# A change to a kernel

A Trainium2 kernel in raw Bass. Each change is traced through the code before it is run; then its result is given, and at the end why.

## The inputs

From the reference program:

~~~python
D_MODEL = 1024
BATCH = 1
SEQ = 512
DEPTH = 1
DEC_BATCH = 8
DEC_SEQ = 16
PAST_LEN = 512
CHUNK = 64
Q_BLOCK = 128
A_HEADS = 4
A_DH = D_MODEL // 16
A_DV = 2 * A_DH
A_WIDTH = A_HEADS * A_DV
G_HEADS = 4
G_DK = D_MODEL // 16
G_DV = D_MODEL // 8
G_WIDTH = G_HEADS * G_DV
G_RANK = 16
G_TAU = 16.0
MIX_WIDTH = A_WIDTH + G_WIDTH
SPLIT_SIZES = (A_HEADS * 2 * A_DH, A_HEADS * 2 * A_DH, A_WIDTH, G_HEADS * G_DK, G_HEADS * G_DK, G_WIDTH, G_RANK, G_WIDTH)
IN_WIDTH = 3088
N_GROUPS = 4
EXPERTS_PER_GROUP = 8
N_EXPERTS = N_GROUPS * EXPERTS_PER_GROUP
TOP_K_INNER = 2
D_EXPERT = D_MODEL // 4
EPS = 1e-6
kernel_name = 'hymba_diffattn_gla_hmoe_stream_step'
_drawn_inputs = setup_inputs
def setup_inputs(seed: int = 0) -> dict:
    key = jax.random.key(seed)
    ks = jax.random.split(key, 26)
    f32 = jnp.float32
    def nrm(k, shape, scale):
        return jax.random.normal(k, shape, f32) * scale
    def gain(k, shape):
        return 1.0 + 0.02 * jax.random.normal(k, shape, f32)
    return {
        'x_prompt': nrm(ks[0], (BATCH, SEQ, D_MODEL), 1.0),
        'x_sample': nrm(ks[1], (DEC_BATCH, DEC_SEQ, D_MODEL), 1.0),
        'cache_k': nrm(ks[2], (DEPTH, DEC_BATCH, PAST_LEN, A_HEADS, 2, A_DH), 1.0),
        'cache_v': nrm(ks[3], (DEPTH, DEC_BATCH, PAST_LEN, A_HEADS, A_DV), 1.0),
        'state_gla': nrm(ks[4], (DEPTH, DEC_BATCH, G_HEADS, G_DK, G_DV), 1.0),
        'norm1_gain': gain(ks[5], (DEPTH, D_MODEL)),
        'w_in': nrm(ks[6], (DEPTH, D_MODEL, IN_WIDTH), D_MODEL ** -0.5),
        'a_q_gain': gain(ks[7], (DEPTH, A_DH)),
        'a_k_gain': gain(ks[8], (DEPTH, A_DH)),
        'lambda_q1': nrm(ks[9], (DEPTH, A_DH), 0.1),
        'lambda_k1': nrm(ks[10], (DEPTH, A_DH), 0.1),
        'lambda_q2': nrm(ks[11], (DEPTH, A_DH), 0.1),
        'lambda_k2': nrm(ks[12], (DEPTH, A_DH), 0.1),
        'a_out_gain': gain(ks[13], (DEPTH, A_DV)),
        'w_a2': nrm(ks[14], (DEPTH, G_RANK, G_HEADS * G_DK), G_RANK ** -0.5),
        'b_a': nrm(ks[15], (DEPTH, G_HEADS * G_DK), 0.1),
        'g_out_gain': gain(ks[16], (DEPTH, G_DV)),
        'w_out': nrm(ks[17], (DEPTH, MIX_WIDTH, D_MODEL), MIX_WIDTH ** -0.5),
        'norm2_gain': gain(ks[18], (DEPTH, D_MODEL)),
        'w_group': nrm(ks[19], (DEPTH, D_MODEL, N_GROUPS), D_MODEL ** -0.5),
        'b_group': nrm(ks[20], (DEPTH, N_GROUPS), 0.01),
        'w_erouter': nrm(ks[21], (DEPTH, D_MODEL, N_EXPERTS), D_MODEL ** -0.5),
        'b_erouter': nrm(ks[22], (DEPTH, N_EXPERTS), 0.01),
        'w_gate': nrm(ks[23], (DEPTH, N_EXPERTS, D_MODEL, D_EXPERT), D_MODEL ** -0.5),
        'w_up': nrm(ks[24], (DEPTH, N_EXPERTS, D_MODEL, D_EXPERT), D_MODEL ** -0.5),
        'w_down': nrm(ks[25], (DEPTH, N_EXPERTS, D_EXPERT, D_MODEL), D_EXPERT ** -0.5),
    }
def setup_inputs(seed=0):
    import zlib
    import numpy as np
    out = dict(_drawn_inputs(seed))
    spreads = {}
    factors = {'a_q_gain': 2.796,
     'a_k_gain': 2.78,
     'lambda_q1': 2.744,
     'lambda_k1': 6.165,
     'b_group': 4.62,
     'b_erouter': 5.695}
    for name, (base, spread) in spreads.items():
        noise = np.random.default_rng([zlib.crc32(name.encode()), seed]).standard_normal(out[name].shape)
        drawn = base * np.exp(spread * noise) if base else spread * noise
        out[name] = __import__('jax').numpy.asarray(drawn.astype(out[name].dtype))
    for name, factor in factors.items():
        out[name] = (out[name] * factor).astype(out[name].dtype)
    return out
~~~

## The kernel

This version passes the check below. Parts that the changes do not touch are left out, as marked.

~~~python
from contextlib import ExitStack
import concourse.bass as bass
from concourse import mybir
F32 = mybir.dt.float32
F32R = mybir.dt.float32r
I32 = mybir.dt.int32
U32 = mybir.dt.uint32
ALU = mybir.AluOpType
ACT = mybir.ActivationFunctionType
AX = mybir.AxisListType
P = 128
D = 1024
DC = D // P
NT = 5
NP = 4
CHUNK = 64
NB = 8
Q = 16
PAST = 512
H = 4
DH = 64
DV = 128
RANK = 16
EPS = 1e-6
LAM_INIT = 0.8 - 0.6 * 1.0
NG = 4
EPG = 8
NE = NG * EPG
FE = 256
CAP = 64
PAIRS = NE // 2
ROUNDS = NT * P // CAP
SLOTS = NE * CAP
GU_W = DC * 2 * FE
DN_W = 2 * D
EXP_W = GU_W + DN_W
CW = NT * 512
NEG = -1e30
C_G, C_GV, C_GR, C_K, C_Q, C_V = range(6)
def build(nc, x, cache_kt, cache_v, state, w_main, w_ga, w_a2b, w_out, cols, k_gain, lam, w_r, b_r,
          w_gu, w_dn, y_out, k_out, v_out, sp_out, ss_out, hn_dram, ye_dram):
    ctx = ExitStack()
    with ctx:
        def sb(name, shape, dt=F32):
            return ctx.enter_context(nc.sbuf_tensor(name, shape, dt))
        def sem(name):
            return ctx.enter_context(nc.semaphore(name))
        bank = [ctx.enter_context(nc.psum_tensor(f"bank{i}", [P, 512], F32)) for i in range(8)]
        X = sb("X", [P, NT, D])
        def overlay(name, words):
            with nc.sbuf_tensor(f"{name}_r", [P, words], F32R) as r:
                pass
            return r, sb(name, [P, words])
        Zpad_r, Zpad = overlay("Zpad", EXP_W - 2 * CW + 6 * CW)
        hbuf_r, hbuf = overlay("hbuf", DC * NT * P)
        W_r, W = overlay("W", 8192)
        G_r, G = overlay("G", 8192)
        R0_r, R0 = overlay("R0", EXP_W)
        Z0 = EXP_W - 2 * CW
        def z(c, i, a=0, b=512):
            o = Z0 + c * CW + i * 512
            return Zpad[:, o + a:o + b]
        def zall(c):
            return Zpad[:, Z0 + c * CW:Z0 + (c + 1) * CW]
        ident = sb("ident", [P, P])
        tri64 = sb("tri64", [P, P])
# ... lines 67 to 72 stand in the diff
        desc = sb("desc", [P, EPG])
        thr = sb("thr", [P, ROUNDS - 1])
        tok_i = sb("tok_i", [P, NT], I32)
        tok = sb("tok", [P, NT])
        bmask = sb("bmask", [P, NB])
        C0 = sb("C0", [P, H * Q])
        C1 = sb("C1", [P, H * Q])
        Cm = sb("Cm", [P, H * Q])
        Cb = sb("Cb", [P, 2, P])
        mA = sb("mA", [P, P])
        mB = sb("mB", [P, CHUNK])
        epsc = sb("epsc", [P, 1])
        colt = sb("colt", [P, 2 * DC + 3])
        g1, g2 = colt[:, 0:DC], colt[:, DC:2 * DC]
        qg, ag, gg = colt[:, 16:17], colt[:, 17:18], colt[:, 18:19]
        ag8 = sb("ag8", [P, 1])
        kg = sb("kg", [P, DH])
        wr = sb("wr", [P, DC, NG + NE])
        br = sb("br", [P, NG + NE])
        ssx = sb("ssx", [P, NT])
        stdx = sb("stdx", [P, NT])
        rx = sb("rx", [P, NT])
        sskq = sb("sskq", [P, 2, NT, 8])
        rkq = sb("rkq", [P, 2, NT, 8])
        lsum = sb("lsum", [P, 2])
        lexp = sb("lexp", [P, 2])
        nlam = sb("nlam", [P, 1])
        em = sb("em", [P, 2, 16])
        gl = sb("gl", [P, 2, 16])
        sso = sb("sso", [P, NT, 8])
        ro = sb("ro", [P, NT, 8])
        junk = sb("junk", [P, DV])
        mx = sb("mx", [P, 2, 2])
        nm = sb("nm", [P, 2, 2])
        es = sb("es", [P, 2, 2])
        ri = sb("ri", [P, 2, 2])
        ss2 = sb("ss2", [P, NT])
        st2 = sb("st2", [P, NT])
        r2 = sb("r2", [P, NT])
        ovf = sb("ovf", [P, 1], I32)
        idx = sb("idx", [P, PAIRS + 1], I32)
        tk = sb("tk", [P, 2, 2, NT])
        dst = sb("dst", [P, PAIRS + 1], I32)
        wk = sb("wk", [P, 2, NT])
        cur = sb("cur", [P, 1])
        hT = G[:, 1024:1024 + DC * NT * P].rearrange("p (c i t) -> p c i t", c=DC, i=NT)
        hL = G_r[:, 1024:1024 + DC * NT * P].rearrange("p (c i t) -> p c i t", c=DC, i=NT)
        hH = hbuf_r[:, :].rearrange("p (c i t) -> p c i t", c=DC, i=NT)
        qT = hbuf[:, 0:H * NT * P].rearrange("p (h t) -> p h t", h=H)
        kT = hbuf[:, H * NT * P:].rearrange("p (h t) -> p h t", h=H)
        mixT = hbuf[:, :].rearrange("p (c t) -> p c t", c=DC)
        xn = [Zpad[:, Z0 + C_Q * CW + k * D:Z0 + C_Q * CW + (k + 1) * D] for k in range(2)]
        xjunk = Zpad[:, Z0 + C_V * CW:Z0 + C_V * CW + D]
# ... lines 126 to 150 left out
        kz = G[:, 6144:8192].rearrange("p (b n) -> p b n", b=NB)
        AT = R0[:, 0:2560].rearrange("p (i h e t) -> p i h e t", i=NT, h=2, e=2)
        qz = R0[:, 2560:4608].rearrange("p (h b t) -> p h b t", h=2, b=NB)
        S = R0[:, 4864:5120].rearrange("p (h v) -> p h v", h=2)
        tmpS = [R0[:, 5120 + k * 512:5632 + k * 512].rearrange("p (b h v) -> p b h v", b=2, h=2) for k in range(2)]
        NER = 3
        E = [[G[:, (2 * k + m) * 512:(2 * k + m + 1) * 512] for m in range(2)] for k in range(NER)]
        PT = [G[:, 3072 + k * 640:3712 + k * 640] for k in range(2)]
        enew = G[:, 4352:5376].rearrange("p (b t) -> p b t", b=NB)
        qbd = G[:, 5376:6400].rearrange("p (b h m q) -> p b h m q", b=NB, h=H, m=2)
        NKV = 5
        Kc = [r.rearrange("p (h t) -> p h t", h=H) for r in
              (W[:, 0:2048], W[:, 4096:6144], R0[:, 0:2048], Zpad[:, 0:2048], R0[:, 4096:6144])]
        Vc = [r.rearrange("p (j n) -> p j n", j=4) for r in
              (W[:, 2048:4096], W[:, 6144:8192], R0[:, 2048:4096], Zpad[:, 2048:4096], Zpad[:, 4096:6144])]
        wo = W[:, :].rearrange("p (c n) -> p c n", c=DC)
        WO_ORDER = (0, 4, 2, 6)
        woL = W_r[:, :].rearrange("p (c n) -> p c n", c=DC)
        KR0 = Z0 + C_K * CW
        woH = {0: [(0, 3 * 512, Zpad_r[:, KR0:KR0 + 3 * 512]), (3 * 512, 512, G_r[:, 11 * 512:12 * 512])],
               4: [(0, 2 * D, R0_r[:, 4 * D:6 * D])], 2: [(0, 2 * D, R0_r[:, 0:2 * D])],
               6: [(0, 2 * D, R0_r[:, 2 * D:4 * D])]}
        def wo_high_of(c0, o):
            for a, n, place in woH[c0]:
                if a <= o < a + n:
                    return place[:, o - a:o - a + 512]
        mixH = G_r[:, 0:DC * NT * P].rearrange("p (c t) -> p c t", c=DC)
        mixL = hbuf_r[:, :].rearrange("p (c t) -> p c t", c=DC)
        hn = [G[:, 6144 + k * D:6144 + (k + 1) * D] for k in range(2)]
        GR0 = Z0 + C_GR * CW
        h2T = [Zpad[:, GR0 + k * D:GR0 + (k + 1) * D].rearrange("p (c t) -> p c t", c=DC) for k in range(2)]
        at = [GR0 + 2048]
        def tmp(n):
            at[0] += n
            assert at[0] <= GR0 + CW
            return Zpad[:, at[0] - n:at[0]]
        NL = NG + NE
        Lg = tmp(NT * NL).rearrange("p (i n) -> p i n", i=NT)
        at[0] = GR0
        gmax = tmp(NT)
        ge = tmp(NT * NG).rearrange("p (i g) -> p i g", i=NT)
        gs = tmp(NT)
        goh = tmp(NT * NG).rearrange("p (i g) -> p i g", i=NT)
        gm2 = tmp(NT)
        egs = tmp(NT * NE).rearrange("p (i g e) -> p i g e", i=NT, g=NG)
        esel = [tmp(NT * EPG).rearrange("p (i e) -> p i e", i=NT) for _ in range(2)]
        oh = [tmp(NT * EPG).rearrange("p (i e) -> p i e", i=NT) for _ in range(2)]
        mk = tmp(2 * NT).rearrange("p (k i) -> p k i", k=2)
        mk2 = tmp(NT)
# ... lines 200 to 206 stand in the diff
        loc = tmp(2 * NT).rearrange("p (k i) -> p k i", k=2)
        qk = tmp(2 * NT).rearrange("p (k i) -> p k i", k=2)
        cmpr = tmp(2 * NT * (ROUNDS - 1)).rearrange("p (m j) -> p m j", m=2 * NT)
        mprod = tmp(2 * NT * NE).rearrange("p (k n) -> p k n", k=2)
        Mp = tmp(4 * NT * PAIRS).rearrange("p (a k i n) -> p a k i n", a=2, k=2, i=NT)
        rmask = tmp(2 * NT).rearrange("p (k i) -> p k i", k=2)
        none = tmp(2 * (PAIRS + 1))
        cnt = tmp(1)
# ... lines 215 to 222 stand in the diff
        gu4 = hbuf[:, D:D + GU_W].rearrange("p (c n) -> p c n", c=DC)
        dn4 = G[:, EXP_W:EXP_W + DN_W].rearrange("p (f n) -> p f n", f=2)
        NXS = 2
        xs = [W[:, k * D:(k + 1) * D] for k in range(NXS)]
        xsT = [W[:, (2 + k) * D:(3 + k) * D].rearrange("p (c s) -> p c s", c=DC) for k in range(2)]
        ysb = [W[:, (4 + k) * D:(5 + k) * D] for k in range(2)]
        sil = [W[:, (6 + k) * D:(6 + k) * D + FE] for k in range(2)]
        hs = [W[:, (6 + k) * D + 256:(6 + k) * D + 256 + FE] for k in range(2)]
        hTs = [W[:, (6 + k) * D + 512:(6 + k) * D + 768].rearrange("p (f s) -> p f s", f=2) for k in range(2)]
        NYG = 3
        yg = [R0[:, k * 2 * D:(k + 1) * 2 * D] for k in range(NYG)]
        ld_x = [sem(f"ld_x{i}") for i in range(NT)]
        ld_cols = sem("ld_cols")
        ld_small = sem("ld_small")
        ld_win = [sem(f"ld_win{k}") for k in range(2)]
        ld_state = sem("ld_state")
        ld_k = [sem(f"ld_k{k}") for k in range(NKV)]
        ld_v = [sem(f"ld_v{k}") for k in range(NKV)]
        woH_ready = sem("woH_ready")
        woL_ready = sem("woL_ready")
        mixH_ready = sem("mixH_ready")
        mixL_ready = sem("mixL_ready")
        ld_gu = [sem(f"ld_gu{k}") for k in range(4)]
        ld_dn = [sem(f"ld_dn{k}") for k in range(4)]
        pool_step = sem("pool_step")
        pool_seen = sem("pool_seen")
        consts = sem("consts")
        dve_step = sem("dve_step")
        act_step = sem("act_step")
        ssq1 = sem("ssq1")
        std1 = sem("std1")
        rstd1 = sem("rstd1")
        xn_ready = sem("xn_ready")
# ... lines 256 to 261 stand in the diff
        pre_done = sem("pre_done")
        gabs_ready = sem("gabs_ready")
        gln_ready = sem("gln_ready")
        la_ready = sem("la_ready")
        lam_mid = sem("lam_mid")
        lam_exp = sem("lam_exp")
        hH_ready = sem("hH_ready")
        hL_ready = sem("hL_ready")
        wH_ready = sem("wH_ready")
        wL_ready = sem("wL_ready")
        half_done = sem("half_done")
        proj_done = sem("proj_done")
        z_free = sem("z_free")
        kqss_ready = sem("kqss_ready")
        kqstd = sem("kqstd")
        k_ready = sem("k_ready")
        q_ready = sem("q_ready")
        b_done = sem("b_done")
        b_ready = sem("b_ready")
        dec_in = sem("dec_in")
        dec_ready = sem("dec_ready")
        at_zero = sem("at_zero")
        qkT_done = sem("qkT_done")
        kT_ready = sem("kT_ready")
        qT_ready = sem("qT_ready")
        gT_done = sem("gT_done")
        gqk_ready = sem("gqk_ready")
        qz_ready = sem("qz_ready")
        ktok_done = sem("ktok_done")
        ktok_ready = sem("ktok_ready")
        kz_ready = sem("kz_ready")
        sc_done = sem("sc_done")
        AT_ready = sem("AT_ready")
        U_done = sem("U_done")
        U_used = sem("U_used")
        St_ready = sem("St_ready")
        Ss_ready = sem("Ss_ready")
        go_done = sem("go_done")
        go_sq = sem("go_sq")
        go_ready = sem("go_ready")
        silu_ready = sem("silu_ready")
        sp_ready = sem("sp_ready")
        ss_ready = sem("ss_ready")
        st_states = sem("st_states")
        st_kv = sem("st_kv")
        att_zero = sem("att_zero")
        s_done = sem("s_done")
        nm_ready = sem("nm_ready")
        e_ready = sem("e_ready")
        p_ready = sem("p_ready")
# ... lines 312 to 368 left out
        def _(sp):
# ... lines 370 to 435 left out
            with sp.Fori(2, NE // 4) as g:
                experts(0, g)
            sp.wait_ge(ovf_ready, 1)
            with sp.If(sp.value_load(ovf[0:1, 0:1]) > 0):
                with sp.Fori(1, ROUNDS) as r:
                    with sp.Fori(0, NE // 4) as g:
                        experts(r * 8, g)
                for k in range(2):
                    sp.wait_ge(st_y[k], ROUNDS * (PAIRS // 2) * 16)
            for k in range(2):
                sp.wait_ge(st_y[k], PAIRS // 2 * 16)
            sp.wait_ge(dn_done, PAIRS)
# ... lines 448 to 455 left out
        def _(pool):
            n = [0]
            def step(ins):
                n[0] += 1
                ins.then_inc(pool_step, 1)
                pool.wait_ge(pool_step, n[0])
            pool.memset(epsc[:, :], EPS)
            pool.memset(ones[:, :], 1.0)
# ... lines 464 to 468 left out
            pool.memset(strict[:, :], 1.0)
# ... lines 470 to 481 left out
            step(pool.affine_select(out=strict[:, :], in_=strict[:, :], compare_op=ALU.is_gt, fill=0.0,
# ... lines 483 to 516 left out
            pool.wait_ge(ss_ready, 1)
            pool.dma_start(ss_out, S0).then_inc(st_states, 16)
            pool.wait_ge(go_done, NT)
            pool.memset(G[:, 4352:6400], 0.0).then_inc(att_zero, 1)
            pool.memset(Cb[:, :, :], 0.0).then_inc(att_zero, 1)
            for i in range(NT):
                pool.wait_ge(hn_ready, i + 1)
                pool.dma_start(hn_dram[i * P:(i + 1) * P, :], hn[i % 2]).then_inc(st_hn[i % 2], 16)
            pool.wait_ge(out_done, 2 * NT)
            step(pool.memset(W[:, 0:NXS * D], 0.0))
            pool.wait_ge(st_hn[0], 3 * 16)
            pool.wait_ge(st_hn[1], 2 * 16)
            def pairs(r):
                def seen():
                    if not isinstance(r, int):
                        pool.sem_inc(pool_seen, 1)
                def scatter(p):
                    pool.wait_ge(ysb_ready, r * 2 * PAIRS + 2 * (p + 1))
                    seen()
                    pool.indirect_dma_start(
                        out=ye_dram, out_offset=bass.IndirectOffsetOnAxis(ap=dst[:, p:p + 1], axis=0),
                        in_=ysb[p % 2], in_offset=None, bounds_check=2 * NT * P - 1, oob_is_err=False,
                    ).then_inc(st_y[p % 2], 16)
                pool.wait_ge(idx_ready, r + 1)
                seen()
                for p in range(PAIRS + 1):
                    if p >= NXS:
                        pool.wait_ge(xsT_done, r * 2 * (PAIRS + 1) + 2 * (p - NXS + 1))
                        seen()
                    pool.indirect_dma_start(
                        out=xs[p % NXS], out_offset=None, in_=hn_dram,
                        in_offset=bass.IndirectOffsetOnAxis(ap=idx[:, p:p + 1], axis=0),
                        bounds_check=NT * P - 1, oob_is_err=False,
                    ).then_inc(gath[p % NXS], 16)
                    if p >= 3:
                        scatter(p - 3)
                for p in range(PAIRS - 2, PAIRS):
                    scatter(p)
            pairs(0)
            pool.wait_ge(ovf_ready, 1)
            with pool.If(pool.value_load(ovf[0:1, 0:1]) > 0):
                with pool.Fori(1, ROUNDS) as r:
                    pool.wait_ge(xsT_done, r * 2 * (PAIRS + 1))
                    pairs(r)
        @block.scalar
        def _(act):
            n = [0]
            def step(ins):
                n[0] += 1
# ... lines 566 to 571 stand in the diff
                act.activation(stdx[:, i:i + 1], ssx[:, i:i + 1], ACT.Sqrt, bias=epsc[:, 0:1],
                               scale=1.0 / D).then_inc(std1, 1)
            def h_high(i):
                act.wait_ge(hT_ready, 2 * i + 2)
                act.activation(hH[:, :, i, :], hT[:, :, i, :], ACT.Copy).then_inc(hH_ready, 1)
            def w_high(c, k):
                act.wait_ge(ld_win[k], (c + 1) * 16)
                act.activation(wH[k], win[k], ACT.Copy).then_inc(wH_ready, 1)
            root(0)
            for i in range(NT):
                if i + 1 < NT:
                    root(i + 1)
                act.wait_ge(rstd1, i + 1)
                if i >= 2:
                    act.wait_ge(xT_done, 2 * (i - 1))
                act.activation(xn[i % 2], X[:, i, :], ACT.Copy, scale=rx[:, i:i + 1]).then_inc(xn_ready, 1)
                if i >= 1:
                    h_high(i - 1)
                if i == 2:
                    w_high(0, 0)
            for i in range(NT):
                act.nop().then_inc(z_free, 1)
            h_high(NT - 1)
            w_high(0, 1)
            act.wait_ge(ld_small, 6 * 16)
            act.activation(wgaH, wga, ACT.Copy).then_inc(wgaH_ready, 1)
            act.wait_ge(lam_mid, 1)
            act.activation(lexp[:, :], lsum[:, :], ACT.Exp).then_inc(lam_exp, 1)
            def evac(c, n_before, i):
                act.wait_ge(proj_done, n_before + i + 1)
                o = c * CW + (Z0 + i * 512)
                act.activation(Zpad[:, bass.ds(o, 512)], bank[i][:, :], ACT.Copy).then_inc(z_free, 1)
            def chunk(c):
                for i in range(2):
                    evac(c, NT * c, i)
                w_high(c + 1, 0)
                for i in range(2, NT):
                    evac(c, NT * c, i)
                w_high(c + 1, 1)
            chunk(0)
            chunk(1)
            act.wait_ge(gabs_ready, 1)
            step(act.activation(gt, gt, ACT.Exp))
            act.activation(gt, gt, ACT.Ln, bias=1.0).then_inc(gln_ready, 1)
            with act.Fori(2, 4) as c:
                chunk(c)
            chunk(4)
            evac(5, 25, 0)
            act.wait_ge(kqss_ready, 1)
# ... lines 621 to 625 left out
            for k in range(3):
                w = 2 if k < 2 else 1
                act.activation(bT[:, :, 256 * k:256 * k + 128 * w].rearrange("p h (i t) -> p i h t", i=w),
                               bank[5 + k][:, 0:256 * w].rearrange("p (i h t) -> p i h t", i=w, h=2),
                               ACT.Copy).then_inc(b_ready, 1)
# ... lines 631 to 638 left out
            for i in range(NT):
                act.wait_ge(qkT_done, NT + i + 1)
                act.activation(qT[:, :, i * P:(i + 1) * P],
                               bank[(NT + i) % 4][:, :].rearrange("p (h t) -> p h t", h=H),
                               ACT.Copy, scale=qg).then_inc(qT_ready, 1)
            for i in range(NT):
                act.wait_ge(ktok_done, i + 1)
                act.activation(ktok[:, i, :], bank[6 + i % 2][:, 0:256], ACT.Copy).then_inc(ktok_ready, 1)
# ... lines 647 to 669 left out
            def pts(m):
# ... lines 671 to 675 left out
                act.activation(PT[m % 2][:, 0:L], bank[4 + m % 2][:, 0:L], ACT.Copy).then_inc(pt_ready, 1)
# ... lines 677 to 705 left out
            def d_pts(b):
# ... lines 707 to 709 left out
                act.activation(PT[b % 2][:, 0:512], bank[4 + b % 2][:, :], ACT.Copy).then_inc(d_pt_ready, 1)
                act.activation(PT[b % 2][:, 512:640], bank[7][:, 0:P], ACT.Copy).then_inc(d_pt_ready, 1)
            def wo_high(n):
# ... lines 713 to 721 left out
                for a, w, place in woH[c]:
                    ins = act.activation(place, W[:, c * D + a:c * D + a + w], ACT.Copy)
                ins.then_inc(woH_ready, 1)
            def mix_g(i):
                act.wait_ge(mT_done, 2 * i + 2)
                act.activation(mixT[:, H:2 * H, i * P:(i + 1) * P],
                               bank[2 * (i % 2) + 1][:, :].rearrange("p (c t) -> p c t", c=H),
                               ACT.Copy, scale=gg).then_inc(mT_g, 1)
                act.wait_ge(mT_g, i + 1)
                act.wait_ge(mT_a, i + 1)
                act.activation(mixH[:, :, i * P:(i + 1) * P], mixT[:, :, i * P:(i + 1) * P],
                               ACT.Copy).then_inc(mixH_ready, 1)
# ... lines 734 to 755 left out
            for i in range(NT):
# ... lines 757 to 763 left out
                act.activation(hn[i % 2], X[:, i, :], ACT.Copy, scale=r2[:, i:i + 1]).then_inc(hn_ready, 1)
# ... lines 765 to 771 left out
            def hidden(r, g, q):
                act.wait_ge(hT_done, (r * 8 + g) * 2 + q + 1)
                act.activation(hTs[q].rearrange("p f s -> p (f s)"), bank[2 + q][:, 0:FE], ACT.Copy).then_inc(hTs_ready, 1)
            def rows(r, g, q, first):
# ... lines 776 to 778 left out
                for hf in range(2):
                    act.activation(ysb[q][:, hf * 512:(hf + 1) * 512], bank[4 + 2 * q + hf][:, :],
                                   ACT.Copy).then_inc(ysb_ready, 1)
# ... lines 782 to 788 left out
            with act.Fori(1, NE // 4) as g:
                group(0, g)
            act.wait_ge(ovf_ready, 1)
            with act.If(act.value_load(ovf[0:1, 0:1]) > 0):
                with act.Fori(1, ROUNDS) as r:
                    with act.Fori(0, NE // 4) as g:
# ... lines 795 to 800 left out
        def _(dve):
            n = [0]
            def step(ins):
                n[0] += 1
                ins.then_inc(dve_step, 1)
                dve.wait_ge(dve_step, n[0])
# ... lines 807 to 1071 left out
                                                ag8[:, 0:1], None, ALU.mult)
                    ins.then_inc(mT_a, 1)
                dve.wait_ge(mixH_ready, i + 1)
                ts = slice(i * P, (i + 1) * P)
                dve.tensor_tensor(mixL[:, :, ts], mixT[:, :, ts], mixH[:, :, ts].bitcast(F32),
                                  ALU.subtract).then_inc(mixL_ready, 1)
            dve.wait_ge(ostd, 2)
            dve.wait_ge(go_ready, 2 * NT)
            dve.wait_ge(ao_ready, NP)
            dve.reciprocal(ro[:, 0:NP, :], ro[:, 0:NP, :])
            step(dve.reciprocal(ro[:, NP, H:], ro[:, NP, H:]))
            for b in range(NB + 1):
                if b < NB:
                    d_max(b)
                if b >= 1:
                    d_comb(b - 1)
                normed(b)
            wo_low(0)
            wo_low(1)
            mix_a(0)
            wo_low(2)
            wo_low(3)
            ao_out(NP, bank[6])
            dve.wait_ge(ostd, 3)
            dve.wait_ge(ao_ready, NT)
            step(dve.reciprocal(ro[:, NP, 0:H], ro[:, NP, 0:H]))
            normed(2 * NP + 1)
            for i in range(1, NT):
                mix_a(i)
            def h2_out(i):
                for q in range(2):
                    dve.wait_ge(h2_done, 2 * i + q + 1)
                    if i >= 2:
                        dve.wait_ge(lg_done, i - 1)
                    dve.tensor_tensor(h2T[i % 2][:, 4 * q:4 * q + 4, :],
                                      bank[q][:, :].rearrange("p (c t) -> p c t", c=4),
                                      bc(g2[:, 4 * q:4 * q + 4], [P, 4, P]), ALU.mult).then_inc(h2_ready, 1)
            for i in range(NT):
                for hf in range(2):
                    dve.wait_ge(out_done, 2 * i + hf + 1)
                    ins = dve.tensor_tensor(X[:, i, hf * 512:(hf + 1) * 512], X[:, i, hf * 512:(hf + 1) * 512],
                                            bank[4 + 2 * (i % 2) + hf][:, :], ALU.add)
                    ins.then_inc(x2_ready, 1)
                dve.wait_ge(x2_ready, 2 * i + 2)
                if i >= 2:
                    dve.wait_ge(st_hn[i % 2], 16 * (i // 2))
                    dve.wait_ge(h2_done, 2 * (i - 1))
                dve.tensor_tensor_reduce(out=hn[i % 2], in0=X[:, i, :], in1=X[:, i, :], scale=1.0, scalar=0.0,
                                         op0=ALU.mult, op1=ALU.add, accum_out=ss2[:, i:i + 1]).then_inc(ssq2, 1)
# ... lines 1121 to 1129 stand in the diff
            ev = Lg[:, :, NG:NL].rearrange("p i (g e) -> p i g e", g=NG)
            def first_max(val, mxout, ohout, m2, w):
                step(dve.tensor_reduce(mxout, val, AX.X, ALU.max))
                step(dve.tensor_tensor(ohout, val, bc(mxout, [P, NT, w]), ALU.is_equal))
                step(dve.tensor_tensor(ohout, ohout, desc[:, 0:w].unsqueeze(1).broadcast_to([P, NT, w]), ALU.mult))
                step(dve.tensor_reduce(m2, ohout, AX.X, ALU.max))
                step(dve.tensor_tensor(ohout, ohout, bc(m2, [P, NT, w]), ALU.is_equal))
            first_max(gl4, gmax, goh, gm2, NG)
            dve.tensor_tensor(ge, gl4, bc(gmax, [P, NT, NG]), ALU.subtract).then_inc(gexp_in, 1)
            step(dve.tensor_tensor(egs, ev, bc(goh, [P, NT, NG, EPG]), ALU.mult))
            step(dve.tensor_reduce(esel[0], egs.rearrange("p i g e -> p i e g"), AX.X, ALU.add))
            first_max(esel[0], mk[:, 0], oh[0], mk2, EPG)
            step(dve.scalar_tensor_tensor(out=esel[1], in0=oh[0], scalar=NEG, in1=esel[0], op0=ALU.mult, op1=ALU.add))
            first_max(esel[1], mk[:, 1], oh[1], mk2, EPG)
            dve.tensor_tensor(dm, mk[:, 1], mk[:, 0], ALU.subtract).then_inc(gexp_in, 1)
            for k in range(2):
                ins = dve.tensor_tensor(M[:, k], bc(goh, [P, NT, NG, EPG]),
                                        oh[k].unsqueeze(2).broadcast_to([P, NT, NG, EPG]), ALU.mult)
            step(ins)
            Mf = M.rearrange("p k i g e -> p k (i g e)")
            dve.tensor_tensor(Ms[:, 0:NT * NE], Mf[:, 0], Mf[:, 1], ALU.add).then_inc(m_ready, 1)
            dve.wait_ge(gexp_out, 2)
            step(dve.tensor_reduce(gs, ge, AX.X, ALU.add))
            step(dve.scalar_tensor_tensor(out=den, in0=dm, scalar=1.0, in1=gs, op0=ALU.add, op1=ALU.mult))
            step(dve.reciprocal(wk[:, 0, :], den))
            step(dve.tensor_tensor(wk[:, 1, :], wk[:, 0, :], dm, ALU.mult))
            for k in range(2):
                mf = M[:, k].rearrange("p i g (n e) -> p i (g n) e", e=2)
                dve.tensor_reduce(pk[:, k], mf[:, :, :, 1], AX.X, ALU.add)
                ins = dve.tensor_reduce(Mp[:, 1, k], mf, AX.X, ALU.add)
            step(ins)
            for k in range(2):
                ins = dve.tensor_tensor(Mp[:, 0, k], Mp[:, 1, k], bc(tk[:, 0, k, :], [P, NT, PAIRS]), ALU.mult)
            step(ins)
            for k in range(2):
                ins = dve.tensor_tensor(Mp[:, 1, k], Mp[:, 1, k], bc(tk[:, 1, k, :], [P, NT, PAIRS]), ALU.mult)
            step(ins)
            dve.wait_ge(rank_done, 1)
            step(dve.tensor_tensor(mprod, Mf, bank[0][:, 0:NT * NE].unsqueeze(1).broadcast_to([P, 2, NT * NE]),
                                   ALU.mult))
            step(dve.tensor_reduce(rk, mprod.rearrange("p k (i n) -> p k i n", i=NT), AX.X, ALU.add))
            dve.tensor_reduce(cnt, bank[0][:, NT * NE:(NT + 1) * NE], AX.X, ALU.max)
            step(dve.tensor_tensor(cmpr, bc(rk.rearrange("p k i -> p (k i)"), [P, 2 * NT, ROUNDS - 1]),
                                   thr[:, :].unsqueeze(1).broadcast_to([P, 2 * NT, ROUNDS - 1]), ALU.is_ge))
            step(dve.tensor_reduce(rn.rearrange("p k i -> p (k i)"), cmpr, AX.X, ALU.add))
            step(dve.scalar_tensor_tensor(out=loc, in0=rn, scalar=-float(CAP), in1=rk, op0=ALU.mult, op1=ALU.add))
            step(dve.scalar_tensor_tensor(out=qk, in0=pk, scalar=float(CAP), in1=loc, op0=ALU.mult, op1=ALU.add))
            step(dve.tensor_tensor(OH, iota128[:, :].unsqueeze(1).broadcast_to([P, 2 * NT, P]),
                                   bc(qk.rearrange("p k i -> p (k i)"), [P, 2 * NT, P]), ALU.is_equal))
            TS = 4
            def tables(r, later):
# ... lines 1181 to 1183 left out
                if later:
                    for q in range(2):
                        dve.wait_ge(st_y[q], r * (PAIRS // 2 * 16))
                tstep(1, dve.tensor_scalar(rmask, rn, cur[:, 0:1], None, ALU.is_equal))
                tstep(2, dve.tensor_scalar(cur[:, :], cur[:, :], 1.0, None, ALU.add))
                for a in range(2):
                    for k in range(2):
                        ins = dve.tensor_tensor(Rt[:, k, :, a, 0:PAIRS], Mp[:, a, k], bc(rmask[:, k], [P, NT, PAIRS]),
# ... lines 1192 to 1198 left out
                n1 = PAIRS + 1
# ... lines 1200 to 1204 left out
            def xsT_out(r, p, q):
                for hf in range(2):
                    dve.wait_ge(xsT_done, r * 2 * (PAIRS + 1) + 2 * p + hf + 1)
# ... lines 1208 to 1213 left out
            def moe(r, later):
                tables(r, later)
                xsT_out(r, 0, 0)
                with dve.Fori(0, NE // 4) as g:
# ... lines 1218 to 1235 left out
        def _(pe):
# ... lines 1237 to 1367 left out
            def outputs(i):
# ... lines 1369 to 1380 left out
                for h2 in range(2):
                    rows = slice(64 * h2, 64 * h2 + 64)
                    for hp in range(2):
# ... lines 1384 to 1386 left out
                        pe.matmul(o[:, v], AT[:, i, hp, h2, :], z(C_GV, i, h * P, (h + 1) * P), start=True, stop=False,
                                  skip_group_check=True)
                        if i < NP:
                            for j in range(2):
                                if 2 * i + j:
                                    t = i * P + j * CHUNK
                                    ins = pe.matmul(o[64 * j:64 * j + 64, v], qt[rows, hp, t:t + CHUNK],
                                                    St[rows, 2 * i + j, hp, :], start=False, stop=True,
                                                    skip_group_check=True)
                        else:
                            for b in range(NB):
                                ins = pe.matmul(o[:, v], qz[rows, hp, b, :], Ss[rows, b, hp, :], start=False,
                                                stop=(b == NB - 1), skip_group_check=True)
# ... lines 1400 to 1412 left out
            def att_scores(m):
# ... lines 1414 to 1420 left out
                for mm in range(2):
                    rows = slice(64 * mm, 64 * mm + 64)
                    o = bank[2 * (m % 2) + mm]
                    pe.matmul(o[:, 0:L], qT[rows, h, i * P:(i + 1) * P], kT[rows, h, 0:L], start=True, stop=False,
                              skip_group_check=True)
                    ins = pe.matmul(o[:, L - CHUNK:L], mA[rows, :], mB[rows, :], start=False, stop=True,
                                    skip_group_check=True)
# ... lines 1428 to 1487 left out
            def d_pv(b):
                pe.wait_ge(d_pt_ready, 2 * b + 2)
                pe.wait_ge(ld_v[b % NKV], 16 * (b // NKV + 1))
                for j in range(5):
                    for h in range(H):
                        rhs = Vc[b % NKV][:, j, h * P:(h + 1) * P] if j < 4 else z(C_V, NP, h * P, (h + 1) * P)
                        o = j * P + 32 * h
                        ins = pe.matmul(bank[6][32 * h:32 * h + 32, (b // 2) * P:(b // 2 + 1) * P],
                                        PT[b % 2][:, o:o + 32], rhs, start=(b % 2 == 0 and j == 0),
                                        stop=(b % 2 == 1 and j == 4), tile_position=(0, 32 * h), skip_group_check=True)
# ... lines 1498 to 1519 left out
                    pe.wait_ge(o_sq, NT)
                    pe.wait_ge(ao_ready, NT)
                if i >= 2:
                    pe.wait_ge(x2_ready, 2 * (i - 2) + hf + 1)
                out = bank[4 + 2 * (i % 2) + hf][:, :]
                ts, cols = slice(i * P, (i + 1) * P), slice(hf * 512, (hf + 1) * 512)
                for n, c0 in enumerate(WO_ORDER):
                    if i == 0 and hf == 0:
                        pe.wait_ge(woL_ready, n + 1)
                    for j in range(2):
                        wh = wo_high_of(c0, j * D + hf * 512)
                        pe.matmul(out, mixH[:, c0 + j, ts], wh, start=(n == 0 and j == 0), stop=False)
                        pe.matmul(out, mixH[:, c0 + j, ts], woL[:, c0 + j, cols], start=False, stop=False)
                        ins = pe.matmul(out, mixL[:, c0 + j, ts], wh, start=False, stop=(n == 3 and j == 1))
                ins.then_inc(out_done, 1)
            def h2_tr(i):
                pe.wait_ge(hn_ready, i + 1)
                if i == 0:
                    pe.wait_ge(mT_a, NT)
                    pe.wait_ge(mT_g, NT)
                for q in range(2):
                    if i >= 1:
                        pe.wait_ge(h2_ready, 2 * (i - 1) + q + 1)
                    for c in range(4):
                        ins = pe.transpose(bank[q][:, c * P:(c + 1) * P], hn[i % 2][:, (4 * q + c) * P:(4 * q + c + 1) * P],
                                           ident[:, :])
                    ins.then_inc(h2_done, 1)
            def router(i):
                pe.wait_ge(h2_ready, 2 * i + 2)
                for c in range(DC):
                    ins = pe.matmul(bank[3][:, i * NL:(i + 1) * NL], h2T[i % 2][:, c, :], wr[:, c, :],
                                    start=(c == 0), stop=(c == DC - 1))
                ins.then_inc(lg_done, 1)
            mix_tr(0)
            mix_tr(1)
            out_proj(0, 0)
            mix_tr(2)
            out_proj(0, 1)
            mix_tr(3)
            mix_tr(4)
            out_proj(1, 0)
            out_proj(1, 1)
            h2_tr(0)
            for i in range(1, NT):
                if i + 1 < NT:
                    out_proj(i + 1, 0)
                if i == 1:
                    router(0)
                h2_tr(i)
# ... lines 1569 to 1578 stand in the diff
                pe.wait_ge(tab_in, r + 1)
                for m in range(2 * NT):
                    ins = pe.matmul(bank[0][:, 0:2 * (PAIRS + 1)], OH[:, m, :],
                                    Rt[:, m // NT, m % NT].rearrange("p a n -> p (a n)"), start=(m == 0),
                                    stop=(m == 2 * NT - 1))
                ins.then_inc(tab_done, 1)
            def xs_tr(r, p, q, half_p):
                pe.wait_ge(gath[q], (r * (PAIRS // 2 + 1 - q) + half_p + 1) * 16)
                for hf in range(2):
                    if not (isinstance(p, int) and isinstance(r, int) and p == 0 and r == 0):
                        pe.wait_ge(xsT_ready, (r * (PAIRS + 1) + p) * 2 + hf - 1)
                    for c in range(4):
                        ins = pe.transpose(bank[hf][:, c * P:(c + 1) * P],
                                           xs[q][:, (4 * hf + c) * P:(4 * hf + c + 1) * P], ident[:, :])
                    ins.then_inc(xsT_done, 1)
            def gate_up(r, g, q, early=False):
                wgu = [gu4 if early and j == 0 else egu[2 * q + j] for j in range(2)]
                for j in range(2):
                    pe.wait_ge(ld_gu[2 * q + j], (r * 8 + g + 1) * 16)
                pe.wait_ge(xsT_ready, (r * (PAIRS + 1) + 2 * g + q + 1) * 2)
                for c in range(DC):
                    for j in range(2):
                        ins = pe.matmul(bank[2 + q][CAP * j:CAP * j + CAP, :], xsT[q][:, c, j * CAP:(j + 1) * CAP],
                                        wgu[j][:, c, :], start=(c == 0), stop=(c == DC - 1),
                                        tile_position=(0, CAP * j))
                ins.then_inc(gu_done, 1)
            def hidden_tr(r, g, q):
                pe.wait_ge(h_ready, (r * 8 + g) * 2 + q + 1)
                for f in range(2):
                    ins = pe.transpose(bank[2 + q][:, f * P:(f + 1) * P], hs[q][:, f * P:(f + 1) * P], ident[:, :])
                ins.then_inc(hT_done, 1)
            def down_proj(r, g, q, first, early=False):
                wdn = [dn4 if early and j == 0 else edn[2 * q + j] for j in range(2)]
                pe.wait_ge(hTs_ready, (r * 8 + g) * 2 + q + 1)
                for j in range(2):
                    pe.wait_ge(ld_dn[2 * q + j], (r * 8 + g + 1) * 16)
                if not first:
                    pe.wait_ge(ysb_ready, r * 2 * PAIRS + g * 4 + 2 * q - 2)
                for hf in range(2):
                    for f in range(2):
                        for j in range(2):
                            ins = pe.matmul(bank[4 + 2 * q + hf][CAP * j:CAP * j + CAP, :],
                                            hTs[q][:, f, j * CAP:(j + 1) * CAP],
                                            wdn[j][:, f, hf * 512:(hf + 1) * 512], start=(f == 0),
                                            stop=(f == 1), tile_position=(0, CAP * j))
                ins.then_inc(dn_done, 1)
            def group(r, g, first=False, early=False):
                gate_up(r, g, 0, early)
                xs_tr(r, 2 * g + 1, 1, g)
                hidden_tr(r, g, 0)
                gate_up(r, g, 1)
                down_proj(r, g, 0, first, early)
                xs_tr(r, 2 * g + 2, 0, g + 1)
                hidden_tr(r, g, 1)
                down_proj(r, g, 1, first)
            tables(0)
# ... lines 1635 to 1637 left out
            with pe.Fori(2, NE // 4) as g:
                group(0, g)
            pe.wait_ge(ovf_ready, 1)
            with pe.If(pe.value_load(ovf[0:1, 0:1]) > 0):
                with pe.Fori(1, ROUNDS) as r:
                    tables(r)
                    xs_tr(r, 0, 0, 0)
                    with pe.Fori(0, NE // 4) as g:
# ... lines 1646 to 1648 left out
def kernel(x_prompt, x_sample, cache_k, cache_v, state_gla, norm1_gain, w_in, a_q_gain, a_k_gain,
# ... lines 1650 to 1665 left out
    gu = np.concatenate([wg, wu], 2).reshape(NE, DC, P, 2 * FE).transpose(0, 2, 1, 3)
    ins = {
# ... lines 1668 to 1680 left out
        "w_gu": gu.reshape(NE * P, GU_W),
        "w_dn": wd.reshape(NE, 2, P, D).transpose(0, 2, 1, 3).reshape(NE * P, DN_W),
# ... lines 1683 to 1705 left out
~~~

## The check

Each version is built for the chip and then run in the instruction-level simulator with its race detector on. The run must end, and the outputs must be finite and agree with the reference within bounds. A version can fail by a data race, a semaphore race, a deadlock, NaN or inf, wrong values, a read of memory that it has not written, or a refusal by the build. The simulator fills memory that was never written with NaN and refuses most reads of bytes that still belong to an earlier tile. The race detector takes semaphore waits and drains, with what follows from them, as order. Queue order serves between TensorE's matmuls and transposes, except in the row-tile case below; on another engine it does not order a compute instruction's write after an earlier compute instruction's read, whatever the distance. It also counts as data races, when nothing orders them, two engines on one PSUM bank and 32-partition quadrant, reads included; two matmuls from different row tiles of one tiling mode into one bank and quadrant; and two Pool instructions in which different Q7 cores both read or both write the same 16 partitions, the cores being counted from each operand's start partition. A wait on an engine's compute instruction covers its earlier compute instructions. Most reads of SBUF or PSUM bytes last written under another tensor's name are refused, padding included.

## Change 1, to the kernel above

~~~diff
--- before.py
+++ after.py
@@ -67,6 +67,8 @@
         tri16 = sb("tri16", [P, P])
         strict = sb("strict", [P, P])
         ones = sb("ones", [P, P])
+        strict_r = sb("strict_r", [P, P], F32R)
+        ones_r = sb("ones_r", [P, P], F32R)
         iota128 = sb("iota128", [P, P])
         iota_i = sb("iota_i", [P, P], I32)
         desc_i = sb("desc_i", [P, EPG], I32)
@@ -200,7 +202,8 @@
         dm = tmp(NT)
         den = tmp(NT)
         M = tmp(2 * NT * NE).rearrange("p (k i g e) -> p k i g e", k=2, i=NT, g=NG)
-        Ms = tmp((NT + 1) * NE)
+        at[0] += (NT + 1) * NE
+        Ms = Zpad_r[:, at[0] - (NT + 1) * NE:at[0]]
         rk = tmp(2 * NT).rearrange("p (k i) -> p k i", k=2)
         pk = tmp(2 * NT).rearrange("p (k i) -> p k i", k=2)
         rn = tmp(2 * NT).rearrange("p (k i) -> p k i", k=2)
@@ -215,8 +218,8 @@
         ovf_f = tmp(1)
         assert at[0] <= GR0 + 2048
         OH0 = KR0
-        Rt = hbuf[:, 0:4 * NT * (PAIRS + 1)].rearrange("p (k i a n) -> p k i a n", k=2, i=NT, a=2)
-        OH = Zpad[:, OH0:OH0 + 1280].rearrange("p (n s) -> p n s", n=2 * NT)
+        Rt = hbuf_r[:, 0:4 * NT * (PAIRS + 1)].rearrange("p (k i a n) -> p k i a n", k=2, i=NT, a=2)
+        OH = Zpad_r[:, OH0:OH0 + 1280].rearrange("p (n s) -> p n s", n=2 * NT)
         ebuf = [R0[:, :], Zpad[:, 0:EXP_W], Zpad[:, Z0 + 6 * CW - EXP_W:], G[:, 0:EXP_W]]
         egu = [e[:, 0:GU_W].rearrange("p (c n) -> p c n", c=DC) for e in ebuf]
         edn = [e[:, GU_W:EXP_W].rearrange("p (f n) -> p f n", f=2) for e in ebuf]
@@ -256,6 +259,7 @@
         xT_done = sem("xT_done")
         hT_ready = sem("hT_ready")
         ga_done = sem("ga_done")
+        masks_ready = sem("masks_ready")
         wgaH_ready = sem("wgaH_ready")
         wgaL_ready = sem("wgaL_ready")
         gaT_ready = sem("gaT_ready")
@@ -566,6 +570,8 @@
                 ins.then_inc(act_step, 1)
                 act.wait_ge(act_step, n[0])
             act.wait_ge(consts, 1)
+            act.activation(strict_r[:, :], strict[:, :], ACT.Copy).then_inc(masks_ready, 1)
+            act.activation(ones_r[:, :], ones[:, :], ACT.Copy).then_inc(masks_ready, 1)
             act.wait_ge(ld_cols, 16)
             def root(i):
                 act.wait_ge(ssq1, i + 1)
@@ -1121,9 +1127,9 @@
                 dve.wait_ge(std2, i + 1)
                 dve.reciprocal(r2[:, i:i + 1], st2[:, i:i + 1]).then_inc(rstd2, 1)
                 h2_out(i)
-            step(dve.memset(Rt, 0.0))
+            step(dve.memset(Rt.bitcast(F32), 0.0))
             dve.wait_ge(lg_done, NT)
-            step(dve.memset(Ms[:, NT * NE:], 0.0))
+            step(dve.memset(Ms[:, NT * NE:].bitcast(F32), 0.0))
             step(dve.tensor_tensor(Lg, bank[3][:, 0:NT * NL].rearrange("p (i n) -> p i n", i=NT),
                                    br[:, :].unsqueeze(1).broadcast_to([P, NT, NL]), ALU.add))
             gl4 = Lg[:, :, 0:NG]
@@ -1569,10 +1575,12 @@
                 if i + 1 < NT:
                     out_proj(i + 1, 1)
                 router(i)
+            pe.wait_ge(masks_ready, 2)
             pe.wait_ge(m_ready, 1)
-            pe.matmul(bank[0][:, 0:(NT + 1) * NE], strict[:, :], Ms, start=True, stop=False, skip_group_check=True)
+            pe.matmul(bank[0][:, 0:(NT + 1) * NE], strict_r[:, :], Ms, start=True, stop=False,
+                      skip_group_check=True)
             for d in range(1, NT + 1):
-                ins = pe.matmul(bank[0][:, d * NE:(NT + 1) * NE], ones[:, :], Ms[:, 0:(NT + 1 - d) * NE],
+                ins = pe.matmul(bank[0][:, d * NE:(NT + 1) * NE], ones_r[:, :], Ms[:, 0:(NT + 1 - d) * NE],
                                 start=False, stop=(d == NT), skip_group_check=True)
             ins.then_inc(rank_done, 1)
             def tables(r):
~~~

### Trace

1. Hunks in order.
   - New SBUF tensors `strict_r` and `ones_r`, [128,128] F32R, 512 B per partition each.
   - `Ms` (192 words) becomes a slice of `Zpad_r` instead of `Zpad`.
   - `Rt` (340 words) moves from `hbuf` to `hbuf_r`. `OH` (1280 words at `KR0`) moves from `Zpad` to `Zpad_r`.
   - New semaphore `masks_ready`.
   - Two ScalarE copies after `consts`, each incrementing `masks_ready`.
   - The memsets of `Rt` and of the tail of `Ms` go through `.bitcast(F32)`.
   - TensorE waits for `masks_ready` 2 and uses the F32R masks in the rank matmuls in `bank[0]`. The table matmuls change dtype through `OH` and `Rt`.

2. Space. The large tensors in bytes are X 20480, Zpad 65536, hbuf 20480, W 32768, G 32768 and R0 24576, together 196608. The printed small tensors add about 10148, with 1024 new, for 207780. The Trainium skill gives about 208 KiB usable, 212992. Roughly 5 KB stays free; rounding the small tensors up to 32 B would take about 0.5 KB of that. `overlay` frees the `_r` tensor before allocating its twin, so it costs nothing. The sum fits, provided the omitted lines declare only views.

3. Does `Ms` still have its old place? With `at[0] = GR0`, the allocations before it are gmax 5, ge 20, gs 5, goh 20, gm2 5, egs 160, esel 80, oh 80, mk 10, mk2 5, dm 5, den 5 and M 320, in all 720. `at[0] += 192` followed by the slice `at[0]-192:at[0]` gives GR0+720 to GR0+912. The next `tmp` starts at 912. The bounds assertion is still made by the next `tmp` and by `assert at[0] <= GR0 + 2048`.

4. Names: is any byte read under a name other than its last writer's?
   - `Ms`: columns 160:192 are written by the memset through a bitcast of `Ms`, so still under Zpad_r. Columns 0:160 are written by `dve.tensor_tensor(Ms[:, 0:NT * NE], ...)`. The only printed readers are the rank matmuls, through `Ms`.
   - `OH`: written whole by the `ALU.is_equal` instruction, 10×128 words, and read by `OH[:, m, :]`.
   - `Rt`: zeroed whole, then columns 0:PAIRS are rewritten in `tables`; TensorE reads all 34 words per (k, i). Column 16 of each row keeps the zero, under hbuf_r.
   - `mprod` and `Mp` read `M`, which stays in `Zpad` and is written there.
   Each reader therefore meets its own tensor's name.

5. Do the moved views collide with others? Z0 is 1024 and CW 2560, so GR0 = 6144 and KR0 = 8704. `OH` spans 8704 to 9984. `ebuf[1]` ends at 6144 and `ebuf[2]` starts at 16384−6144 = 10240. `Rt` spans hbuf 0 to 340, and `gu4` starts at 1024. Addresses are as before; only the names differ. Earlier TensorE reads of `woH` and `mixL` in those bytes are over before these writes, since VectorE has waited for `out_done` up to 2·NT = 10.

6. Is `strict` complete when ScalarE copies it? `step(pool.affine_select(out=strict...))` increments `pool_step` on completion and Pool waits for it. The memset of `ones` comes earlier still. ScalarE's copies sit after `act.wait_ge(consts, 1)`. The line that increments `consts` is among the omitted lines, so its place relative to the strict select cannot be read. The printed memsets of `epsc` and `ones` carry no increment, which suits one increment after the constant block but does not prove it.

7. `masks_ready`: two increments, both from ScalarE, in FIFO order, and one waiter at 2. No other increment or clear is printed. ScalarE reaches them without needing anything from TensorE's late wait, so no cycle arises. `strict_r` and `ones_r` have one writer each and are written in full before that wait passes.

8. Operands. The rank matmuls pair `strict_r`/`ones_r` with `Ms`, F32R on both sides. The table matmuls pair `OH` with `Rt`, again both F32R. Moving widths are 192, 192−32d for d = 1..5 (160 down to 32), and 34; outputs are within 512 columns. `Rt[:, m // NT, m % NT]` merges a and n, with a stepping 17 and n 17 long, so it is contiguous. Starts are 4-byte aligned. VectorE writing an F32R result from F32 inputs already happens in `mixL`, and ScalarE Copy to F32R in `mixH`.

9. Might the build refuse an F32 memset feeding an F32R matmul, since that write does no rounding? `.bitcast(F32)` on an F32R view occurs on `mixH`, but there as a read. Here F32 zeros are written to bytes that TensorE later reads as F32R. The Trainium skill does not say that a producer must round. Zero needs no rounding, so the value is sound. A builder check on the producer's dtype remains a residual risk.

10. Does F32R lose value? Masks, `Ms` and `OH` are 0 or 1, exact in any rounding, and PSUM accumulates in fp32, so ranks are exact integers. `Rt` holds `Mp` times a mask, where `Mp[:, 0/1, k]` is a 0/1 pair indicator times `tk`. The filling of `tk` is omitted. The bounds `NT * P - 1` and `2 * NT * P - 1` suggest numbers up to about 1280, or 11 significant bits. The hi/lo splits elsewhere show that F32R is shorter than fp32; the Trainium skill does not give its width. `none`, a scratch in the router region, suggests that empty slots are marked after the matmul and not by a large offset in `tk`. `OH` selects one row per slot, so each sum has at most one nonzero term.

11. Ordering near the rank and table matmuls. `Ms` is finished at `m_ready`: the tail memset is a `step`, and the add carries the increment. `rank_done` guards VectorE's read of `bank[0]`, and `tab_in` guards `OH` and `Rt`. None of these waits was removed. Faster matmuls change timing only. The accumulation flags are unchanged: start on the full 192 columns, then adds on subsets.

12. Weighing. No printed line yields a certain fault. The riskiest new accesses are the `Rt` read in F32R, whose integers should fit, and the `strict` copy, guarded by `act.wait_ge(consts, 1)` and then `masks_ready`. A build refusal over the bitcast memset comes next, then rounded indices. The forecast is a pass.

Verdict before the run: it passes the check (chance of passing: 77 in 100).

### Result

The version passed the check.

## Why change 1 passed

A near version read memory that it had not written, or went out of bounds:

~~~text
RuntimeError: Attempt to read data for sbuf tensor strict_r (id: 20) accessed memory that's potentially conflicting with
  - strict (line 45, 
~~~

From that version to this one (the hunks that bear on the fault; one other is left out):

~~~diff
--- before.py
+++ after.py
@@ -66,6 +66,8 @@
         tri64 = sb("tri64", [P, P])
         tri16 = sb("tri16", [P, P])
-        strict_r, strict = overlay("strict", P)
-        ones_r, ones = overlay("ones", P)
+        strict = sb("strict", [P, P])
+        ones = sb("ones", [P, P])
+        strict_r = sb("strict_r", [P, P], F32R)
+        ones_r = sb("ones_r", [P, P], F32R)
         iota128 = sb("iota128", [P, P])
         iota_i = sb("iota_i", [P, P], I32)
@@ -201,6 +203,6 @@
         den = tmp(NT)
         M = tmp(2 * NT * NE).rearrange("p (k i g e) -> p k i g e", k=2, i=NT, g=NG)
-        Ms = tmp((NT + 1) * NE)
-        Ms_r = Zpad_r[:, at[0] - (NT + 1) * NE:at[0]]
+        at[0] += (NT + 1) * NE
+        Ms = Zpad_r[:, at[0] - (NT + 1) * NE:at[0]]
         rk = tmp(2 * NT).rearrange("p (k i) -> p k i", k=2)
         pk = tmp(2 * NT).rearrange("p (k i) -> p k i", k=2)
@@ -217,8 +219,6 @@
         assert at[0] <= GR0 + 2048
         OH0 = KR0
-        Rt = hbuf[:, 0:4 * NT * (PAIRS + 1)].rearrange("p (k i a n) -> p k i a n", k=2, i=NT, a=2)
-        OH = Zpad[:, OH0:OH0 + 1280].rearrange("p (n s) -> p n s", n=2 * NT)
-        Rt_r = hbuf_r[:, 0:4 * NT * (PAIRS + 1)].rearrange("p (k i m) -> p k i m", k=2, i=NT)
-        OH_r = Zpad_r[:, OH0:OH0 + 1280].rearrange("p (n s) -> p n s", n=2 * NT)
+        Rt = hbuf_r[:, 0:4 * NT * (PAIRS + 1)].rearrange("p (k i a n) -> p k i a n", k=2, i=NT, a=2)
+        OH = Zpad_r[:, OH0:OH0 + 1280].rearrange("p (n s) -> p n s", n=2 * NT)
         ebuf = [R0[:, :], Zpad[:, 0:EXP_W], Zpad[:, Z0 + 6 * CW - EXP_W:], G[:, 0:EXP_W]]
         egu = [e[:, 0:GU_W].rearrange("p (c n) -> p c n", c=DC) for e in ebuf]
@@ -570,4 +571,6 @@
                 act.wait_ge(act_step, n[0])
             act.wait_ge(consts, 1)
+            act.activation(strict_r[:, :], strict[:, :], ACT.Copy).then_inc(masks_ready, 1)
+            act.activation(ones_r[:, :], ones[:, :], ACT.Copy).then_inc(masks_ready, 1)
             act.wait_ge(ld_cols, 16)
             def root(i):
@@ -1125,7 +1128,7 @@
                 dve.reciprocal(r2[:, i:i + 1], st2[:, i:i + 1]).then_inc(rstd2, 1)
                 h2_out(i)
-            step(dve.memset(Rt, 0.0))
+            step(dve.memset(Rt.bitcast(F32), 0.0))
             dve.wait_ge(lg_done, NT)
-            step(dve.memset(Ms[:, NT * NE:], 0.0))
+            step(dve.memset(Ms[:, NT * NE:].bitcast(F32), 0.0))
             step(dve.tensor_tensor(Lg, bank[3][:, 0:NT * NL].rearrange("p (i n) -> p i n", i=NT),
                                    br[:, :].unsqueeze(1).broadcast_to([P, NT, NL]), ALU.add))
@@ -1573,9 +1576,10 @@
                     out_proj(i + 1, 1)
                 router(i)
+            pe.wait_ge(masks_ready, 2)
             pe.wait_ge(m_ready, 1)
-            pe.matmul(bank[0][:, 0:(NT + 1) * NE], strict_r[:, :], Ms_r, start=True, stop=False,
+            pe.matmul(bank[0][:, 0:(NT + 1) * NE], strict_r[:, :], Ms, start=True, stop=False,
                       skip_group_check=True)
             for d in range(1, NT + 1):
-                ins = pe.matmul(bank[0][:, d * NE:(NT + 1) * NE], ones_r[:, :], Ms_r[:, 0:(NT + 1 - d) * NE],
+                ins = pe.matmul(bank[0][:, d * NE:(NT + 1) * NE], ones_r[:, :], Ms[:, 0:(NT + 1 - d) * NE],
                                 start=False, stop=(d == NT), skip_group_check=True)
             ins.then_inc(rank_done, 1)
@@ -1583,5 +1587,6 @@
                 pe.wait_ge(tab_in, r + 1)
                 for m in range(2 * NT):
-                    ins = pe.matmul(bank[0][:, 0:2 * (PAIRS + 1)], OH_r[:, m, :], Rt_r[:, m // NT, m % NT], start=(m == 0),
+                    ins = pe.matmul(bank[0][:, 0:2 * (PAIRS + 1)], OH[:, m, :],
+                                    Rt[:, m // NT, m % NT].rearrange("p a n -> p (a n)"), start=(m == 0),
                                     stop=(m == 2 * NT - 1))
                 ins.then_inc(tab_done, 1)
~~~

The easiest place to break was the name under which TensorE reads the masks and the one-hot operands. The check refuses most reads of bytes last written under another tensor's name.

In the near version `strict_r, strict = overlay("strict", P)` put two names on the same bytes. The code writes `strict` (`pool.affine_select(out=strict...)`), while the rank matmul took `strict_r[:, :]`. The message names exactly that pair: a read of `strict_r` conflicting with `strict`. In that version `Ms_r`, `OH_r` and `Rt_r` likewise named bytes written as `Ms`, `OH` and `Rt`. The run stopped at `strict_r`, so those reads are not run.

The passing version allocates `strict_r` and `ones_r` separately. It fills them with `act.activation(strict_r[:, :], strict[:, :], ACT.Copy)` and its twin for `ones_r`, and holds TensorE at `pe.wait_ge(masks_ready, 2)`. `Ms`, `OH` and `Rt` are now views of `Zpad_r` and `hbuf_r`, written and read under those names. The zero fills use `.bitcast(F32)` on the same views, so the untouched `Rt` columns and the tail of `Ms` are covered too.

The rule comes from the check and the message, not a skill page.

On a chip. No chip run of this version is shown, and a pass in the simulator leaves that open.

The trace in hindsight. The forecast was right. Step 4 decided it, asking "is any byte read under a name other than its last writer's?" and closing `Ms`, `OH` and `Rt`; step 7 closed the two masks.

Step 10 has one false line, "`OH` selects one row per slot": `OH` holds a single 1 for each of 2·NT·P = 1280 rows over 128 columns, ten per column on average. `Mp` and `rmask` inside `Rt` reduce each sum to at most one nonzero term, so its conclusion stands.

Steps 6 and 10 rested on omitted lines (the `consts` increment, the filling of `tk`), and the use of `none` was a guess. The pass settles, for the simulator, the doubts about the `consts` increment and `tk` and step 9's about the bitcast memset; it does not show what `none` is used for.

To carry over. When matmul operands get a view of another dtype through a second tensor name on the same bytes, check for each that its last writer before the read used that same name, fills and padding columns included.
